# A change to a kernel

A Trainium2 kernel in Tile. Each change is traced through the code before it is run; then its result is given, and at the end why.

## The inputs

From the reference program:

~~~python
D_MODEL = 1024
BATCH = 1
SEQ = 512
DEPTH = 2
DEC_BATCH = 1
DEC_SEQ = 64
PAST_LEN = 256
CHUNK = 64
N_META = 16
D_RNN = D_MODEL
N_RNN_BLOCKS = 8
RNN_BLOCK = D_RNN // N_RNN_BLOCKS
CONV_W = 4
LRU_C = 8.0
N_HEADS = 8
HEAD_DIM = D_MODEL // (2 * N_HEADS)
V_DIM = 2 * HEAD_DIM
QK_W = N_HEADS * 2 * HEAD_DIM
D_ATT = N_HEADS * V_DIM
IN_COLS = 2 * D_RNN + 2 * QK_W + 2 * D_ATT + 2 * D_MODEL
Q_BLOCK = 128
ROPE_THETA = 10000.0
EPS = 1e-6
kernel_name = "hawk_diffattn_gated_stream_step"
F32 = jnp.float32
_drawn_inputs = setup_inputs
def setup_inputs(seed: int = 0) -> dict:
    key = jax.random.key(seed)
    ks = jax.random.split(key, 32)
    def nrm(k, shape, scale):
        return jax.random.normal(k, shape, F32) * scale
    u = jax.random.uniform(ks[12], (DEPTH, D_RNN), F32, 0.9, 0.999)
    return {
        "x_prompt": nrm(ks[0], (BATCH, SEQ, D_MODEL), 1.0),
        "x_sample": nrm(ks[1], (DEC_BATCH, DEC_SEQ, D_MODEL), 1.0),
        "cache_k": nrm(ks[2], (DEPTH, DEC_BATCH, PAST_LEN, N_HEADS, 2, HEAD_DIM), 1.0),
        "cache_v": nrm(ks[3], (DEPTH, DEC_BATCH, PAST_LEN, N_HEADS, V_DIM), 1.0),
        "state_conv": nrm(ks[4], (DEPTH, DEC_BATCH, CONV_W - 1, D_RNN), 1.0),
        "state_rnn": nrm(ks[5], (DEPTH, DEC_BATCH, D_RNN), 0.5),
        "meta_tokens": nrm(ks[6], (N_META, D_MODEL), 1.0),
        "norm_w": 1.0 + nrm(ks[7], (DEPTH, D_MODEL), 0.01),
        "w_in": nrm(ks[8], (DEPTH, D_MODEL, IN_COLS), D_MODEL ** -0.5),
        "conv_w": nrm(ks[9], (DEPTH, CONV_W, D_RNN), CONV_W ** -0.5),
        "conv_b": nrm(ks[10], (DEPTH, D_RNN), 0.01),
        "w_rg": nrm(ks[11], (DEPTH, N_RNN_BLOCKS, RNN_BLOCK, RNN_BLOCK), RNN_BLOCK ** -0.5),
        "b_rg": nrm(ks[13], (DEPTH, D_RNN), 0.01),
        "w_ig": nrm(ks[14], (DEPTH, N_RNN_BLOCKS, RNN_BLOCK, RNN_BLOCK), RNN_BLOCK ** -0.5),
        "b_ig": nrm(ks[15], (DEPTH, D_RNN), 0.01),
        "lru_lambda": jnp.log(u) - jnp.log1p(-u),
        "lambda_q1": nrm(ks[16], (DEPTH, HEAD_DIM), 0.1),
        "lambda_k1": nrm(ks[17], (DEPTH, HEAD_DIM), 0.1),
        "lambda_q2": nrm(ks[18], (DEPTH, HEAD_DIM), 0.1),
        "lambda_k2": nrm(ks[19], (DEPTH, HEAD_DIM), 0.1),
        "subln_w": 1.0 + nrm(ks[20], (DEPTH, V_DIM), 0.01),
        "w_proj_rnn": nrm(ks[21], (DEPTH, D_RNN, D_MODEL), D_RNN ** -0.5),
        "w_proj_att": nrm(ks[22], (DEPTH, D_ATT, D_MODEL), D_ATT ** -0.5),
        "w_out": nrm(ks[23], (DEPTH, D_MODEL, D_MODEL), D_MODEL ** -0.5),
        "final_norm_w": 1.0 + nrm(ks[24], (D_MODEL,), 0.01),
    }
def setup_inputs(seed=0):
    import zlib
    import numpy as np
    out = dict(_drawn_inputs(seed))
    spreads = {}
    factors = {'norm_w': 4.846,
     'b_rg': 8.0,
     'b_ig': 8.0,
     'lambda_q2': 2.682,
     'lambda_k2': 8.0,
     'subln_w': 8.0,
     'final_norm_w': 32.409,
     'cache_k': 8.0,
     'cache_v': 8.0,
     'conv_b': 4.622}
    for name, (base, spread) in spreads.items():
        noise = np.random.default_rng([zlib.crc32(name.encode()), seed]).standard_normal(out[name].shape)
        drawn = base * np.exp(spread * noise) if base else spread * noise
        out[name] = __import__('jax').numpy.asarray(drawn.astype(out[name].dtype))
    for name, factor in factors.items():
        out[name] = (out[name] * factor).astype(out[name].dtype)
    return out
~~~

## The kernel

This version passes the check below. Parts that the changes do not touch are left out, as marked.

~~~python
import math
from contextlib import ExitStack
import numpy as np
import concourse.bass as bass
import concourse.tile as tile
from concourse import mybir
from concourse._compat import with_exitstack
import concourse._compat as _compat
def _warn_once_fixed(msg, *args, **kwargs):
    kwargs.pop("level", None)
    pass
_compat.warn_once_per_call_stack = _warn_once_fixed
_compat.log.warn_once_per_call_stack = _warn_once_fixed
try:
    import concourse.bass as _b
    _b.log.warn_once_per_call_stack = _warn_once_fixed
except Exception:
    pass
FT = mybir.dt.float32
FR = mybir.dt.float32r
BF = mybir.dt.bfloat16
I32 = mybir.dt.int32
AF = mybir.ActivationFunctionType
OP = mybir.AluOpType
AX = mybir.AxisListType
D = 1024
DEPTH = 2
NS, NM, NF = 64, 16, 512
T = NS + NM + NF
PAST = 256
NH = 8
KT = 8
EPS = 1e-6
XR, ZR, QO, KO, VO, ZA, GR, GA = [i * 1024 for i in range(8)]
TW = 596
ARENA = 52
MASKED = -3.0e38
def f32(ap):
    return ap.bitcast(FT)
def type_segments(l, c0, n):
    bounds = ((0, 64, "S"), (64, 80, "M"), (80, T, "F")) if l == 0 else ((0, 16, "M"), (16, 80, "S"), (80, T, "F"))
    out = []
    for a, b, t in bounds:
        lo, hi = max(a, c0), min(b, c0 + n)
        if lo < hi:
            out.append((lo, hi - lo, t, lo - a))
    return out
CANON = {"S": 0, "M": 64, "F": 80}
def canon_segments(l, c0, n):
    if l == 0:
        return [(c0, n, c0)]
    return [(a, m, CANON[t] + i) for a, m, t, i in type_segments(l, c0, n)]
@with_exitstack
def tile_kernel(ctx, tc, I, O):
    nc = tc.nc
    V, S, P, PE, SY = nc.vector, nc.scalar, nc.gpsimd, nc.tensor, nc.sync
    ctx.enter_context(tc.manual_schedule())
    def pool(name, **kw):
        return tc.tile_pool(name=name, bufs=1, reuse_waits="tile", **kw)
# ... lines 60 to 63 left out
    dr = ctx.enter_context(tc.tile_pool(name="dr", bufs=1, space=bass.MemoryType.DRAM))
    ps = ctx.enter_context(pool("ps", space=bass.MemoryType.PSUM))
    def blk(name, dt=FT, w=T):
        return ar.tile([128, w], dt, name=name, tag="blk", bufs=ARENA)
    def ps_d():
        return ps.tile([128, 512], FT, name="pd", bufs=2)
    def ps_t():
        return ps.tile([128, 512], FT, name="pt", bufs=3)
    def ps_s():
        return ps.tile([128, 2, 512], FT, name="pss")
    def ps_o():
        return ps.tile([128, 512], FT, name="po")
    def small(name, n, dt=FT, bufs=2):
        return sm.tile([128, n], dt, name=name, bufs=bufs)
    seq, index = [], {}
    def add(key, *loads):
        index[key] = len(seq)
        seq.append(loads)
    def col(w, c):
        return w[:, c:c + 128].rearrange("(k p) c -> p k c", p=128)
    def order_rnn():
        return ["ga0", "ga1", "ga2", "ga3", "ga4", "ga5", "xr0", "zr0", "ga6", "xr1", "zr1", "ga7", "xr2", "zr2", "pa0",
                "xr3", "zr3", "pa1", "xr4", "zr4", "xr5", "zr5", "pa2", "xr6", "zr6", "xr7", "zr7", "pa3", "pa4",
                "pa5", "pa6", "pa7"]
    for l in range(DEPTH):
        win = I["w_in"][l]
        for h in range(NH):
            add((l, f"A{h}"), col(win, QO + 128 * h), col(win, KO + 128 * h))
            add((l, f"B{h}"))
            add((l, f"V{h}"), col(win, VO + 128 * h))
            add((l, f"Z{h}"), col(win, ZA + 128 * h))
        for nm in order_rnn():
            c = 128 * int(nm[2:])
            add((l, nm), col(I["w_proj_att"][l], c) if nm[:2] == "pa" else col(win, {"ga": GA, "xr": XR, "zr": ZR}[nm[:2]] + c))
        for j in range(KT):
            add((l, f"gr{j}"), col(win, GR + 128 * j))
# ... lines 100 to 106 left out
    def wdma(n):
        if n < len(seq):
            stg[n] = []
            for src in seq[n]:
                t = wp.tile([128, KT, 128], FT, name="stg", bufs=4)
                SY.dma_start(t, src)
                stg[n].append(t)
    def wparts(piece):
        n, q = divmod(piece, 2)
# ... lines 116 to 123 left out
        else:
            k = slice(4 * q, 4 * q + 4)
            yield stg[n][0][:, k], wt[n][0][:, k], wt[n][1][:, k]
    def whi(piece):
        n, q = divmod(piece, 2)
        if n < len(seq):
            if q == 0:
                wt[n] = [wp.tile([128, KT, 128], FR, name=x, bufs=3) for x in ("wh", "wl")]
            for src, hi, lo in wparts(piece):
                S.activation(hi, src, AF.Copy)
    def wlo(piece, E=V):
        if piece < 2 * len(seq):
            for src, hi, lo in wparts(piece):
                E.tensor_tensor(lo, src, f32(hi), op=OP.subtract)
    deferred = []
    def later(f):
        deferred.append(f)
    def flush():
        fs = deferred[:]
        deferred.clear()
        for f in fs:
            f()
    active = []
    def step():
        for g in list(active):
            try:
                next(g)
            except StopIteration:
                active.remove(g)
    upto = {}
    def ahead(f, last):
        for i in range(upto[f], last + 1):
            f(i)
        upto[f] = max(upto[f], last + 1)
    def dense(key, xs, evac, cols, hook=None, banks=(ps_d, ps_d)):
        n = index[key]
        single = len(cols) == 1
        ahead(wdma, n + 3 + single)
        wh, wl = wt[n]
        xh, xl = xs
        for hf, (c0, m) in enumerate(cols):
            p = banks[hf]()
            i = 0
            for k in range(KT):
                for a, b in ((wh, xh), (wh, xl), (wl, xh)):
                    PE.matmul(p[:, :m], a[:, k], b[k][:, c0:c0 + m], start=(i == 0), stop=(i == 23))
                    i += 1
            flush()
            if hook:
                hook(hf)
            evac(hf, c0, m, p)
            step()
            if single:
                ahead(whi, 2 * n + 5)
            ahead(wlo, 2 * n + (5 if single else hf + 3))
            ahead(whi, 2 * n + (6 if single else hf + 4))
        del wt[n]
    ALL = [(0, 296), (296, 296)]
    def live(l):
        return ALL if l == 0 else [(16, 288), (304, 288)]
    ident = cn.tile([128, 128], FT, name="ident")
    S.dma_start(ident, I["ident"])
    prm_in = blk("prm_in", w=256).rearrange("p (a b) -> p a b", a=2)
    def prow(c, r0, src, n, q=SY):
        q.dma_start(prm_in[r0:r0 + n, c, :], src)
    prow(0, 0, I["norm_w"].rearrange("l (j p) -> (l j) p", p=128), 16, S)
# ... lines 190 to 200 left out
    rc = cn.tile([128, T], FT, name="rc")
    rs = cn.tile([128, T], FT, name="rs")
    rb = cn.tile([128, T], FT, name="rb")
    def load_rope(l, q):
        for k, t in enumerate((rc, rs)):
            for c, n, src in canon_segments(l, 0, T):
                q.dma_start(t[:, c:c + n], I["rope"][k][:, src:src + n])
# ... lines 208 to 211 left out
    for i, nm in enumerate(("lambda_q1", "lambda_k1", "lambda_q2", "lambda_k2")):
# ... lines 213 to 223 left out
    ones = cn.tile([128, 128], FT, name="ones")
    V.memset(ones, 1.0)
    MAGIC = 0x5F3759DF
# ... lines 227 to 232 left out
        for _ in range(3):
# ... lines 234 to 241 left out
    TILES = [(80 + 128 * i, 128) for i in range(4)] + [(0, 80)]
    def rstd(ss, n=5, E=V):
        v = small("v5", 5)[:, :n]
        E.tensor_scalar(v, ss, 1.0 / D, EPS, op0=OP.mult, op1=OP.add)
        return rsqrt(v, n, E)
# ... lines 247 to 262 left out
    def set_rb(y, E=V):
        for t, (c, n) in enumerate(TILES):
            dg = sm.tile([128, 128], FT, name="dg", bufs=3)
            E.tensor_scalar(dg[:n, :n], ident[:n, :n], y[:n, t:t + 1], None, op0=OP.mult)
            p = ps_t()
            PE.matmul(p[:, :n], ones[:n, :], dg[:n, :n], start=True, stop=True)
            S.activation(rb[:, c:c + n], p[:, :n], AF.Copy)
        V.tensor_tensor(rc, rc, rb, op=OP.mult)
        V.tensor_tensor(rs, rs, rb, op=OP.mult)
    hsp = [dr.tile([KT, 128, T], FT, name=f"hsp{l}") for l in range(DEPTH)]
    prm = cn.tile([128, 2, 128], FT, name="prm")
    nw = cn.tile([128, 16], FT, name="nw")
    hb = cn.tile([128, 32], FT, name="hb")
    spc = cn.tile([128, 2, 16], FT, name="spc")
    lm = cn.tile([128, 8], FT, name="lm")
    msk = cn.tile([2, 416], BF, name="msk")
    def norm_w(l, j): return nw[:, 8 * l + j:8 * l + j + 1]
    def conv_w(l, k, j): return prm[:, 0, 16 + 32 * l + 8 * k + j:16 + 32 * l + 8 * k + j + 1]
    def conv_b(l, j): return prm[:, 0, 80 + 8 * l + j:80 + 8 * l + j + 1]
    def state_rnn(l, j): return prm[:, 1, 16 + 8 * l + j:16 + 8 * l + j + 1]
    def state_conv(l, k, j): return prm[:, 1, 32 + 24 * l + 8 * k + j:32 + 24 * l + 8 * k + j + 1]
    def half_brg(l, j): return hb[:, 8 * l + j:8 * l + j + 1]
    def half_big(l, j): return hb[:, 16 + 8 * l + j:16 + 8 * l + j + 1]
    def sp_m4(l, j): return spc[:, 0, 8 * l + j:8 * l + j + 1]
    def sp_p2(l, j): return spc[:, 1, 8 * l + j:8 * l + j + 1]
    def neg_lam(l): return lm[:, 4 + l:5 + l]
    def sub_w(l): return lm[:, 6 + l:7 + l]
    lam_init = [0.8 - 0.6 * math.exp(-0.3 * l) for l in range(DEPTH)]
    def parameter_steps():
        for _ in range(6):
# ... lines 293 to 312 left out
        for _ in range(8):
# ... lines 314 to 331 left out
        V.tensor_scalar(hb, prm[:, 0, 96:128], 0.5, None, op0=OP.mult)
    def split(x, c0=0, name="s"):
        hi, lo = blk(name + "h", FR), blk(name + "l", FR)
        S.activation(hi[:, c0:], x[:, c0:], AF.Copy)
        later(lambda: V.tensor_tensor(lo[:, c0:], x[:, c0:], f32(hi[:, c0:]), op=OP.subtract))
        return hi, lo
# ... lines 338 to 340 left out
    ss0 = cn.tile([128, 2, 5], FT, name="ss0")
# ... lines 342 to 348 left out
    def products(k, n):
        for u, hf, p in units:
            if u == n:
                c0, m = ALL[hf]
                for i, (a, b) in enumerate(((0, hwh), (0, hwl), (1, hwh))):
                    PE.matmul(p[:, :m], wt[n][a][:, k], b[k][:, c0:c0 + m], start=(k == 0 and i == 0),
                              stop=(k == KT - 1 and i == 2))
    def squares(g):
        for t, (c, n) in enumerate(TILES):
            if t < 3:
                S.activation(junk[0][:n], xt[t][g][:n], AF.Square, accum_out=ss0[:n, g, t:t + 1])
            else:
                V.scalar_tensor_tensor(junk[1][:n], xt[t][g][:n], 1.0, xt[t][g][:n], op0=OP.mult, op1=OP.mult,
                                       accum_out=ss0[:n, g, t:t + 1])
    def rows_to_channels(k):
        g, kk = divmod(k, 4)
        ks = slice(128 * kk, 128 * kk + 128)
        pa = ps_t()
        for t in range(4):
            PE.transpose(pa[:, 128 * t:128 * (t + 1)], xt[t][g][:, ks], ident)
        if kk == 0:
            pbs[g] = ps_o()
            for i in range(4):
                PE.transpose(pbs[g][:, 80 * i:80 * i + 80], xt[4][g][:80, 128 * i:128 * i + 128], ident[:80, :80])
        pb = pbs[g][:, 80 * kk:80 * kk + 80]
        hc = hcs[k]
        S.activation(hwh[k][:, 80:], pa, AF.Copy, scale=norm_w(0, k))
        S.activation(hwh[k][:, :80], pb, AF.Copy, scale=norm_w(0, k))
        if k % 2 == 0:
            V.tensor_copy(hc[:, 80:], pa)
            V.tensor_copy(hc[:, :80], pb)
        else:
            S.activation(hc[:, 80:], pa, AF.Copy)
            S.activation(hc[:, :80], pb, AF.Copy)
        V.scalar_tensor_tensor(hwl[k], hc, norm_w(0, k), f32(hwh[k]), op0=OP.mult, op1=OP.subtract)
    pbs = {}
    squares(0)
# ... lines 386 to 415 left out
    products(5, 0)
    products(6, 0)
    products(7, 0)
    set_rb(y0, P)
    for k in range(4, KT):
        products(k, 1)
    del wt[0], wt[1]
    wdma(4)
    upto.update({wdma: 5, wlo: 6, whi: 6})
    def head_steps(l, h, at, AM, VM, QF, KF, ck, cv, vT, zg, oa):
        nq_s = 80 if l == 0 else 64
        P.tensor_copy(VM[:, :, :NM], vT[:, 64:80].unsqueeze(1).to_broadcast([128, 4, NM]))
        kc = at.tile([128, PAST], FT, name="kc")
        pk = ps_o()
        for t in range(2):
            PE.transpose(pk[:, 128 * t:128 * (t + 1)], ck[:, t], ident)
        S.activation(kc, pk[:, :PAST], AF.Copy)
        yield
        ks = [at.tile([128, PAST + T], FR, name=f"ks{c}") for c in range(2)]
        qs = [blk(f"qs{c}", FR) for c in range(2)]
        ql = blk("ql", FR)
        a, b = slice(0, 64), slice(64, 128)
        def build(c):
            own, oth = (a, b) if c == 0 else (b, a)
            S.activation(ks[c][own, :PAST], kc[own], AF.Copy)
            S.activation(ks[c][own, PAST:], KF[own], AF.Copy)
            S.activation(qs[c][own], QF[own], AF.Copy)
            S.activation(qs[c][oth], QF[own], AF.Copy)
            def lows():
                V.tensor_tensor(ks[c][oth, :PAST], kc[own], f32(ks[c][own, :PAST]), op=OP.subtract)
                V.tensor_tensor(ks[c][oth, PAST:], KF[own], f32(ks[c][own, PAST:]), op=OP.subtract)
                V.tensor_tensor(ql[own], QF[own], f32(qs[c][own]), op=OP.subtract)
            later(lows)
        Z = at.tile([128, 2, 5], FT, name="Z", bufs=2)
        ss = at.tile([128, 5], FT, name="ss", bufs=2)
        P.memset(Z, 1.0)
        P.memset(ss, 1.0)
        AT, PT, pcs = {}, {}, {}
        def scores(p, slot, c, q0, nq, k0, n, mask):
            hi = a if c == 0 else b
            nn = max(n, 256)
            PE.matmul(p[:nq, slot, :nn], qs[c][:, q0:q0 + nq], ks[c][:, k0:k0 + nn], start=True, stop=False)
            if mask == "S":
                PE.matmul(p[:nq, slot, :n], msk[:, :80], msk[:, 80:80 + n], start=False, stop=False)
            PE.matmul(p[:nq, slot, :nn], ql[hi, q0:q0 + nq], ks[c][hi, k0:k0 + nn], start=False, stop=True)
        def combine(i, nq, n):
            rz = at.tile([128, 1], FT, name="rz", bufs=2)
            V.reciprocal(rz[:nq], Z[:nq, 1, i:i + 1])
            V.scalar_tensor_tensor(rz[:nq], rz[:nq], neg_lam(l)[:nq], Z[:nq, 0, i:i + 1], op0=OP.mult, op1=OP.mult)
            AT[i] = blk("AT")
            p0, p1 = pcs[i, 0], pcs[i, 1]
            m = NM if i < 4 else 0
            if m:
                V.scalar_tensor_tensor(AM[:, i, :m], p1[:, :m], rz, p0[:, :m], op0=OP.mult, op1=OP.add)
            V.scalar_tensor_tensor(AT[i][:nq, m:n], p1[:nq, m:n], rz[:nq], p0[:nq, m:n], op0=OP.mult, op1=OP.add)
        def S_step(i, c=None):
            if i < 4:
                q0, nq, k0, n, mask = 80 + 128 * i, 128, PAST + 64, 16 + 128 * (i + 1), "F"
            else:
                q0, nq, k0 = 0, nq_s, 0
                n, mask = (336, "S") if l == 0 else (320, None)
            p = ps_s()
            nm = at.tile([128, 2], FT, name="nm", bufs=2)
            if c is None:
                for cc in range(2):
                    scores(p, cc, cc, q0, nq, k0, n, mask)
                if mask == "F":
                    V.memset(p[:64, :, n - 64:n], MASKED)
                V.tensor_reduce(nm[:nq], p[:nq, :, :n], axis=AX.X, op=OP.max, negate=True)
                for cc in range(2):
                    pcs[i, cc] = blk("P")
                    S.activation(pcs[i, cc][:nq, :n], p[:nq, cc, :n], AF.Exp, bias=nm[:nq, cc:cc + 1],
                                 accum_out=Z[:nq, cc, i:i + 1])
                later(lambda: combine(i, nq, n))
            else:
                scores(p, 0, c, q0, nq, k0, 264, None)
                scores(p, 1, c, q0, nq, k0 + 264, 264, None)
                V.memset(p[:64, 1, 200:264], MASKED)
                V.tensor_reduce(nm[:, :1], p[:, :, :264], axis=AX.XY, op=OP.max, negate=True)
                pcs[i, c] = blk("P")
                S.activation(pcs[i, c][:, :528].rearrange("p (a b) -> p a b", a=2), p[:, :, :264], AF.Exp,
                             bias=nm[:, :1], accum_out=Z[:, c, i:i + 1])
                if c == 1:
                    later(lambda: combine(i, 128, 528))
        def T_step(i):
            t = PT[i] = at.tile([128, i + 1 if i < 4 else 3, 128], FT, name=f"PT{i}")
            A = AT[i]
            pa = ps_t()
            if i < 4:
                for j in range(i + 1):
                    PE.transpose(pa[:, 128 * j:128 * (j + 1)], A[:, 16 + 128 * j:144 + 128 * j], ident)
                S.activation(t.rearrange("p a b -> p (a b)"), pa[:, :128 * (i + 1)], AF.Copy)
            else:
                nq = nq_s
                for j in range(2):
                    PE.transpose(pa[:, 128 * j:128 * j + nq], A[:nq, 128 * j:128 * (j + 1)], ident[:nq, :nq])
                PE.transpose(pa[:nq, 256:256 + nq], A[:nq, 256:256 + nq], ident[:nq, :nq])
                pv = pa.rearrange("p (a b) -> p a b", b=128)
                S.activation(t[:, 0:2, :nq], pv[:, 0:2, :nq], AF.Copy)
                V.tensor_copy(t[:nq, 2, :nq], pv[:nq, 2, :nq])
        def PV_step(i, p):
            t, nq = PT[i], 128 if i < 4 else nq_s
            if i < 4:
                o, r = p[:, :128], slice(32 * i, 32 * i + NM)
                PE.matmul(o, PM[r], vm[r], start=True, stop=False)
                for j in range(i + 1):
                    PE.matmul(o, t[:, j], vt[:, j], start=False, stop=(j == i))
            else:
                for j in range(2):
                    PE.matmul(p[:nq, :128], t[:, j, :nq], cv[:, j], start=(j == 0), stop=False)
                PE.matmul(p[:nq, :128], t[:nq, 2, :nq], vt[:nq, 4], start=False, stop=True)
            V.tensor_copy(oraw[:nq, i], p[:nq, :128])
            sq = at.tile([128, 128], FT, name="sq")
            S.activation(sq[:nq], oraw[:nq, i], AF.Square, accum_out=ss[:nq, i:i + 1])
        build(0)
        yield
        build(1)
        yield
        kt = at.tile([128, 608], FT, name="kt")
        V.transpose(kt[:, 0:576], KF[:, 0:576])
        V.transpose(kt[:, 576:608], KF[:, 560:592])
        nk = O["new_k_prompt"][l, 0, :, h].rearrange("t c d -> t (c d)")
        ns = O["new_k_sample"][l, 0, :, h].rearrange("t c d -> t (c d)")
        for g in range(4):
            r, c = slice(32 * g, 32 * g + 32), slice(32 * g, 32 * g + 32)
            SY.dma_start(nk[0:512, c].rearrange("(b i) j -> i b j", i=32), kt[r, 64:576].rearrange("p (b j) -> p b j", j=32))
            SY.dma_start(ns[:, c].rearrange("(b i) j -> i b j", i=32), kt[r, 0:64].rearrange("p (b j) -> p b j", j=32))
            SY.dma_start(nk[496:528, c], kt[r, 576:608])
        S_step(3, 0)
        yield
        vt = at.tile([128, 5, 128], FT, name="vt")
        vm = at.tile([128, 128], FT, name="vm")
        pa = ps_t()
        for j in range(4):
            PE.transpose(pa[:, 128 * j:128 * (j + 1)], vT[:, 80 + 128 * j:208 + 128 * j], ident)
        pb = ps_t()
        PE.transpose(pb[:80, :128], vT[:, :80], ident)
        PE.transpose(pb[:, 128:256], VM.rearrange("p a b -> p (a b)"), ident)
        S.activation(vt[:, 0:4].rearrange("p a b -> p (a b)"), pa, AF.Copy)
        V.tensor_copy(vt[:80, 4], pb[:80, :128])
        V.tensor_copy(vm, pb[:, 128:256])
        nv = O["new_v_prompt"][l, 0, :, h, :]
        SY.dma_start(nv[16:].rearrange("(j p) e -> p j e", p=128), vt[:, 0:4])
        SY.dma_start(nv[:16], vm[:16])
        SY.dma_start(O["new_v_sample"][l, 0, :, h, :], vt[:64, 4])
        S_step(3, 1)
        yield
        S_step(2)
        yield
        oraw = at.tile([128, 5, 128], FT, name="oraw")
        S_step(1)
        T_step(3)
        yield
        S_step(0)
        T_step(2)
        yield
        S_step(4)
        T_step(1)
        yield
        T_step(0)
        PM = at.tile([128, 128], FT, name="PM")
        pm = ps_t()
        PE.transpose(pm[:, :128], AM.rearrange("p a b -> p (a b)"), ident)
        V.tensor_copy(PM, pm[:, :128])
        yield
        T_step(4)
        PV_step(3, ps_o())
        PV_step(2, ps_t())
        yield
        PV_step(1, ps_o())
        PV_step(0, ps_t())
        yield
        PV_step(4, ps_t())
        rz0 = at.tile([128, 5], FT, name="rz0", bufs=2)
        V.reciprocal(rz0, Z[:, 0])
        yield
        v = at.tile([128, 5], FT, name="vv", bufs=2)
        P.tensor_tensor(v, ss, rz0, op=OP.mult)
        P.tensor_tensor(v, v, rz0, op=OP.mult)
        P.tensor_scalar(v, v, 1.0 / 128, EPS, op0=OP.mult, op1=OP.add)
        y = rsqrt(v, 5, P)
        P.tensor_tensor(y, y, rz0, op=OP.mult)
        yield
        yield
        on = at.tile([128, 5, 128], FT, name="on")
        P.tensor_tensor(on[:, 0:4], oraw[:, 0:4], y[:, 0:4].unsqueeze(2).to_broadcast([128, 4, 128]), op=OP.mult)
        P.tensor_scalar(on[:nq_s, 4], oraw[:nq_s, 4], y[:nq_s, 4:5], None, op0=OP.mult)
        yield
        pa = ps_t()
        for i in range(4):
            PE.transpose(pa[:, 128 * i:128 * (i + 1)], on[:, i], ident)
        pb = ps_t()
        PE.transpose(pb[:, :nq_s], on[:nq_s, 4], ident[:nq_s, :nq_s])
        o = oa[h] = blk("oa")
        c0 = 0 if l == 0 else 16
        V.scalar_tensor_tensor(o[:, 80:], pa, sub_w(l), zg[:, 80:], op0=OP.mult, op1=OP.mult)
        V.scalar_tensor_tensor(o[:, c0:80], pb[:, :nq_s], sub_w(l), zg[:, c0:80], op0=OP.mult, op1=OP.mult)
    def head(l, h, at, AM, VM, hw, oa, hook, after):
        ck = at.tile([128, 2, 128], FT, name="ck", bufs=2)
        SY.dma_start(ck, I["cache_k"][l, 0, :, h].rearrange("(t p) c d -> p t (c d)", p=128))
        cv = at.tile([128, 2, 128], FT, name="cv", bufs=3)
        SY.dma_start(cv, I["cache_v"][l, 0, :, h, :].rearrange("(t p) e -> p t e", p=128))
        QF, KF, vT, zt, zg = [None] * 5
        t1, t2, t3, t4 = [None] * 4
        def evac_a(hf, c0, m, p):
            nonlocal t1, t4
            if hf == 0:
                t1, t4 = blk("t1"), blk("t4")
            for a, n, cc in canon_segments(l, c0, m):
                V.tensor_tensor(t1[:, cc:cc + n], p[:, a - c0:a - c0 + n], rc[:, a:a + n], op=OP.mult)
                V.tensor_tensor(t4[:, cc:cc + n], p[:, a - c0:a - c0 + n], rs[:, a:a + n], op=OP.mult)
        def evac_b(hf, c0, m, p):
            nonlocal t2, t3, QF, KF
            if hf == 0:
                t2, t3, QF, KF = blk("t2"), blk("t3"), blk("QF"), blk("KF")
            for a, n, cc in canon_segments(l, c0, m):
                V.tensor_tensor(t2[:, cc:cc + n], p[:, a - c0:a - c0 + n], rs[:, a:a + n], op=OP.mult)
                V.tensor_tensor(t3[:, cc:cc + n], p[:, a - c0:a - c0 + n], rc[:, a:a + n], op=OP.mult)
            cs = slice(c0, c0 + m)
            for g in range(4):
                dst, r0 = (QF, KF)[g // 2], 64 * (g % 2)
                rows = slice(32 * g, 32 * g + 32)
                P.tensor_tensor(dst[r0:r0 + 32, cs], t1[rows, cs], t2[rows, cs], op=OP.subtract)
                P.tensor_tensor(dst[r0 + 32:r0 + 64, cs], t3[rows, cs], t4[rows, cs], op=OP.add)
        def evac_v(hf, c0, m, p):
            nonlocal vT
            if hf == 0:
                vT = blk("vT")
            for a, n, cc in canon_segments(l, c0, m):
                V.tensor_tensor(vT[:, cc:cc + n], p[:, a - c0:a - c0 + n], rb[:, a:a + n], op=OP.mult)
        def evac_z(hf, c0, m, p):
            nonlocal zt, zg
            if hf == 0:
                zt, zg = blk("zt"), blk("zg")
            silu(zt, zg, c0, m, p)
        if l == 0 and h == 0:
            def evac_ab(hf):
                if hf == 0:
                    ahead(whi, 7)
                    ahead(wlo, 6)
                    active.append(parameter_steps())
                for i, (c0, m) in enumerate(ALL):
                    (evac_a, evac_b)[hf](i, c0, m, units[2 * hf + i][2])
            dense((l, f"V{h}"), hw, evac_v, ALL, evac_ab, (ps_o, ps_t))
            for k in range(KT):
                SY.dma_start(hsp[0][k], hcs[k])
            hcs.clear()
        elif hook:
            held = []
            def hold(hf, c0, m, p):
                held.append((hf, c0, m, p))
            def evac_ab(hf, c0, m, p):
                hold(hf, c0, m, p)
                if hf == 0:
                    after()
                    for x in held[:2]:
                        evac_a(*x)
                else:
                    for x in held[2:]:
                        evac_b(*x)
            dense((l, f"A{h}"), hw, hold, ALL, hook)
            two = ps_s()
            dense((l, f"B{h}"), hw, evac_ab, ALL, None, (lambda: two[:, 0], lambda: two[:, 1]))
            dense((l, f"V{h}"), hw, evac_v, ALL)
        else:
            dense((l, f"A{h}"), hw, evac_a, ALL)
            dense((l, f"B{h}"), hw, evac_b, ALL)
            dense((l, f"V{h}"), hw, evac_v, ALL)
        dense((l, f"Z{h}"), hw, evac_z, live(l))
        active.append(head_steps(l, h, at, AM, VM, QF, KF, ck, cv, vT, zg, oa))
    def silu(zt, zg, c0, m, p):
        cs = slice(c0, c0 + m)
        V.tensor_tensor(zt[:, cs], p[:, :m], rb[:, cs], op=OP.mult)
        S.activation(zg[:, cs], zt[:, cs], AF.Tanh, scale=0.5)
        later(lambda: V.scalar_tensor_tensor(zg[:, cs], zg[:, cs], 1.0, zt[:, cs], op0=OP.add, op1=OP.mult))
    def rnn_steps(l, j, xb, zg, orr, NSt, rp):
        def rblk(name, dt=FT):
            return rp.tile([128, TW], dt, name=name, tag="r", bufs=9)
        gw = rp.tile([128, 2, 128], FT, name="gw", bufs=2)
        SY.dma_start(gw[:, 0], I["w_rg"][l, j])
        SY.dma_start(gw[:, 1], I["w_ig"][l, j])
        xc = rblk("xc")
        P.tensor_scalar(xc, xb[:, 0:TW], conv_w(l, 0, j), conv_b(l, j), op0=OP.mult, op1=OP.add)
# ... lines 699 to 704 left out
        gh = rp.tile([128, 2, 128], FR, name="gh", bufs=2)
        gl = rp.tile([128, 2, 128], FR, name="gl", bufs=2)
        xh, xl = rblk("xh", FR), rblk("xl", FR)
        S.activation(xh, xc, AF.Copy)
        S.activation(gh, gw, AF.Copy)
        P.tensor_tensor(gl, gw, f32(gh), op=OP.subtract)
        yield
        V.tensor_tensor(xl, xc, f32(xh), op=OP.subtract)
        yield
        tg = []
        for g, bias in ((0, half_brg(l, j)), (1, half_big(l, j))):
            p = ps_s()
            for i, (w, x) in enumerate(((gh, xh), (gh, xl), (gl, xh))):
                for hf in range(2):
                    PE.matmul(p[:, hf, :298], w[:, g], x[:, 298 * hf:298 * hf + 298], start=(i == 0), stop=(i == 2))
            t = rblk(f"tg{g}")
            S.activation(t.rearrange("p (a b) -> p a b", a=2), p[:, :, :298], AF.Tanh, bias=bias, scale=0.5)
            tg.append(t)
            yield
        v, u = tg
        e, q, a = rblk("e"), rblk("q"), v
        S.activation(e, v, AF.Exp, bias=sp_m4(l, j), scale=sp_m4(l, j))
        S.activation(v, v, AF.Tanh, bias=sp_p2(l, j), scale=sp_p2(l, j))
        S.activation(q, v, AF.Sqrt)
        V.scalar_tensor_tensor(u, u, 1.0, xc, op0=OP.add, op1=OP.mult)
        yield
        V.scalar_tensor_tensor(a, e, 1.0, v, op0=OP.add, op1=OP.mult)
        P.tensor_scalar(a, a, -1.0, 1.0, op0=OP.mult, op1=OP.add)
        yield
        V.scalar_tensor_tensor(e, e, 1.0, q, op0=OP.add, op1=OP.mult)
        yield
        V.scalar_tensor_tensor(u, e, 0.5, u, op0=OP.mult, op1=OP.mult)
# ... lines 737 to 744 left out
        for c, n, t0 in (((0, 64, 531), (64, 528, 0)) if l == 0 else ((16, 64, 531), (80, 512, 16))):
            V.scalar_tensor_tensor(o[:, c:c + n], hs[:, t0:t0 + n], 0.5, zg[:, c:c + n], op0=OP.mult, op1=OP.mult)
    def split_steps(xs, out, c0, name, per=1):
        for i in range(KT):
            out[i] = split(xs[i], c0, name)
            xs[i] = None
            if i % per == per - 1:
                yield
    hw = (hwh, hwl)
    hook = after = None
    for l in range(DEPTH):
        last = l == DEPTH - 1
        lc0 = 0 if l == 0 else 16
        oa, orr = [None] * KT, [None] * KT
        oas, ors = [None] * KT, [None] * KT
        ats = ExitStack()
        at = ats.enter_context(pool(f"at{l}"))
        AM, VM = [at.tile([128, 4, 32], FT, name=x) for x in ("AM", "VM")]
        P.memset(AM, 0.0)
        P.memset(VM, 0.0)
        for h in range(NH):
            head(l, h, at, AM, VM, hw, oa, hook, after)
            hook = after = None
        tga = [None] * KT
        ready, rp, rps = [], None, ExitStack()
        NSt = None
        def chains():
            done, since = 0, 99
            while done < KT:
                since += 1
                if ready and since >= 4:
                    active.append(rnn_steps(l, *ready.pop(0), orr, NSt, rp))
                    done, since = done + 1, 0
                yield
        for nm in order_rnn():
            j = int(nm[2:])
            if nm.startswith("ga"):
                def evac(hf, c0, m, p):
                    if hf == 0:
                        tga[j] = blk("tg")
                    cs = slice(c0, c0 + m)
                    V.tensor_tensor(tga[j][:, cs], p[:, :m], rb[:, cs], op=OP.mult)
                    S.activation(tga[j][:, cs], tga[j][:, cs], AF.Tanh, scale=0.5)
                dense((l, nm), hw, evac, live(l))
            elif nm.startswith("pa"):
                if nm == "pa0":
                    assert all(x is not None for x in oas)
                    flush()
                    oax = ([x[0] for x in oas], [x[1] for x in oas])
                    oas = None
                def evac(hf, c0, m, p):
                    cs = slice(c0, c0 + m)
                    V.scalar_tensor_tensor(tga[j][:, cs], tga[j][:, cs], 1.0, p[:, :m], op0=OP.add, op1=OP.mult)
                dense((l, nm), oax, evac, live(l))
            elif nm.startswith("xr"):
                base = {"M": 3, "F": 19, "S": 534}
                xb = blk("xb", w=600)
# ... lines 802 to 805 left out
                def evac(hf, c0, m, p):
                    for a, n, ty, i in type_segments(l, c0, m):
                        V.tensor_tensor(xb[:, base[ty] + i:base[ty] + i + n], p[:, a - c0:a - c0 + n], rb[:, a:a + n],
                                        op=OP.mult)
                dense((l, nm), hw, evac, ALL)
            else:
                zt, zg = None, None
                def evac(hf, c0, m, p):
                    nonlocal_z(hf)
                    silu(zz[0], zz[1], c0, m, p)
                zz = [None, None]
                def nonlocal_z(hf):
                    if hf == 0:
                        zz[0], zz[1] = blk("zt"), blk("zg")
                dense((l, nm), hw, evac, live(l))
                ready.append((j, xb, zz[1]))
            if rp is None and not active:
                ats.close()
                rp = rps.enter_context(pool(f"rp{l}"))
                NSt = rp.tile([128, 2, 32], FT, name="NSt")
                active.append(chains())
                active.append(split_steps(oa, oas, lc0, "oa"))
        del oax
        def states_out():
            yield
            p = ps_t()
            PE.transpose(p[:64, :128], NSt.rearrange("p a b -> p (a b)"), ident)
            no = rp.tile([64, 128], FT, name="no")
            S.activation(no, p[:64, :128], AF.Copy)
            for t, nm in enumerate(("prompt", "sample")):
                SY.dma_start(O["new_conv_" + nm][l, 0].rearrange("k (j p) -> (k j) p", p=128), no[32 * t:32 * t + 24])
                SY.dma_start(O["new_rnn_" + nm][l, 0].rearrange("(j p) -> j p", p=128), no[32 * t + 24:32 * t + 32])
            rps.close()
        tgr = [None] * KT
        stage = 0
        for j in range(KT):
            def evac(hf, c0, m, p):
                if hf == 0:
                    tgr[j] = blk("tg")
                cs = slice(c0, c0 + m)
                V.tensor_tensor(tgr[j][:, cs], p[:, :m], rb[:, cs], op=OP.mult)
                S.activation(tgr[j][:, cs], tgr[j][:, cs], AF.Tanh, scale=0.5)
# ... lines 848 to 858 left out
            def evac(hf, c0, m, p):
                if hf == 0:
                    mh.append(blk("mh", FR))
                    ml.append(blk("ml", FR))
                cs = slice(c0, c0 + m)
                x, y = tgr[j], tga[j]
                V.scalar_tensor_tensor(x[:, cs], x[:, cs], 1.0, p[:, :m], op0=OP.add, op1=OP.mult)
                V.tensor_tensor(y[:, cs], x[:, cs], y[:, cs], op=OP.add)
                S.activation(mh[j][:, cs], y[:, cs], AF.Copy, scale=0.5)
                lo = (lambda y, hi, lo: lambda: V.scalar_tensor_tensor(lo, y, 0.5, f32(hi), op0=OP.mult, op1=OP.subtract))(
                    y[:, cs], mh[j][:, cs], ml[j][:, cs])
                later(lo)
# ... lines 871 to 876 left out
        def load_h(part, j):
            if j == KT:
                part, j = part + 1, 0
            if part < (2 if last else 1):
                hos[part, j] = blk("ho")
                c0, m = ((16, 320), (336, 256))[part] if last else (0, T)
                SY.dma_start(hos[part, j][:, c0:c0 + m], hsp[l][j][:, c0:c0 + m])
        load_h(0, 0)
        if not last:
# ... lines 886 to 914 left out
            yy, after = [], lambda: set_rb(yy[0])
            def hook(hf, acc=acc):
                if hf == 0:
                    yy.append(sums([acc], TILES))
        else:
            fin = ctx.enter_context(pool("fin"))
            Y = fin.tile([128, 5, D], FT, name="Y")
            fwr = fin.tile([8, 128], FT, name="fwr")
            SY.dma_start(fwr, I["final_norm_w"].rearrange("(j p) -> j p", p=128))
            fw = fin.tile([128, 8], FT, name="fw")
# ... lines 925 to 928 left out
            def to_tokens(j, x, tiles):
                p = ps_t()
                for i, (t, c) in enumerate(tiles):
                    n = 64 if t == 4 else 128
                    PE.transpose(p[:n, 128 * i:128 * (i + 1)], x[:, c:c + n], ident)
                t = tiles[0][0]
                S.activation(Y[:, t:t + 2, 128 * j:128 * (j + 1)], p[:, :256].rearrange("p (a b) -> p a b", b=128), AF.Copy)
                if len(tiles) == 3:
                    V.tensor_copy(Y[:64, 4, 128 * j:128 * (j + 1)], p[:64, 256:384])
            def token_step(j, x, tiles):
                to_tokens(j, x, tiles)
                yield
            def scale_out(t, y, i, E, q, c):
                n = 64 if t == 4 else 128
                if E is S:
                    S.activation(Y[:n, t, c], Y[:n, t, c], AF.Copy, scale=y[:n, i:i + 1])
                else:
                    E.tensor_scalar(Y[:n, t, c], Y[:n, t, c], y[:n, i:i + 1], None, op0=OP.mult)
                dst = O["y_prompt"][0, 128 * t:128 * (t + 1), c] if t < 4 else O["y_sample"][0][:, c]
                q.dma_start(dst, Y[:n, t, c])
            def first_out(xs, tiles):
                yield
                y = sums(xs, [(c, 64 if t == 4 else 128) for t, c in tiles])
                yield
                for i, (t, c) in enumerate(tiles):
                    scale_out(t, y, i, V, SY, slice(0, D))
                    yield
# ... lines 956 to 985 left out
_INS = ["x_prompt", "x_sample", "cache_k", "cache_v", "state_conv", "state_rnn", "meta_tokens", "norm_w", "w_in",
        "conv_w", "conv_b", "w_rg", "b_rg", "w_ig", "b_ig", "lru_lambda", "lambda_q1", "lambda_k1", "lambda_q2",
        "lambda_k2", "subln_w", "w_proj_rnn", "w_proj_att", "w_out", "final_norm_w"]
_OUTS = [("y_prompt", (1, 512, 1024)), ("y_sample", (1, 64, 1024)), ("new_k_prompt", (2, 1, 528, 8, 2, 64)),
# ... lines 990 to 992 left out
def _constants():
# ... lines 994 to 998 left out
    rope = np.stack([np.tile(np.cos(ang), (4, 1)), np.tile(np.sin(ang), (4, 1))]).astype(np.float32)
# ... lines 1000 to 1006 left out
def kernel(**inputs):
# ... lines 1008 to 1010 left out
    arrays, I, O = {}, {}, {}
    data = {name: np.ascontiguousarray(inputs[name]) for name in _INS}
    data.update(_constants())
    for name, a in data.items():
        arrays[f"in_{name}_dram"] = a
        I[name] = nc.dram_tensor(f"in_{name}_dram", a.shape, mybir.dt.from_np(a.dtype), kind="ExternalInput").ap()
    for name, shape in _OUTS:
        O[name] = nc.dram_tensor(f"out_{name}_dram", shape, FT, kind="ExternalOutput").ap()
# ... lines 1019 to 1023 left out
~~~

## The check

Each version is built for the chip and then run in the instruction-level simulator with its race detector on. The run must end, and the outputs must be finite and agree with the reference within bounds. A version can fail by a data race, a semaphore race, a deadlock, NaN or inf, wrong values, a read of memory that it has not written, or a refusal by the build. The simulator fills memory that was never written with NaN and refuses most reads of bytes that still belong to an earlier tile. Tile gives a tile its slot at its first write; tiles of one tag take their slots in the order in which the code first writes them, while other ready work may be reordered; a deadlock over slots is found when the kernel is built. The race detector takes semaphore waits and drains, with what follows from them, as order. Queue order serves between TensorE's matmuls and transposes, except in the row-tile case below; on another engine it does not order a compute instruction's write after an earlier compute instruction's read, whatever the distance. It also counts as data races, when nothing orders them, two engines on one PSUM bank and 32-partition quadrant, reads included; two matmuls from different row tiles of one tiling mode into one bank and quadrant; and two Pool instructions in which different Q7 cores both read or both write the same 16 partitions, the cores being counted from each operand's start partition. A wait on an engine's compute instruction covers its earlier compute instructions. Most reads of SBUF or PSUM bytes last written under another tensor's name are refused, padding included.

## Change 1, to the kernel above

~~~diff
--- before.py
+++ after.py
@@ -422,14 +422,22 @@
     del wt[0], wt[1]
     wdma(4)
     upto.update({wdma: 5, wlo: 6, whi: 6})
-    def head_steps(l, h, at, AM, VM, QF, KF, ck, cv, vT, zg, oa):
+    def blocked(x):
+        t = blk("bt", w=608)
+        V.transpose(t[:, :x.shape[1]], x)
+        return t
+    def blocks_out(t, b0, b1, dst):
+        for g in range(4):
+            r = slice(32 * g, 32 * g + 32)
+            SY.dma_start(dst[:, r].rearrange("(b i) j -> i b j", i=32),
+                         t[r, 32 * b0:32 * b1].rearrange("p (b j) -> p b j", j=32))
+    def tail_out(t, b, dst):
+        for g in range(4):
+            SY.dma_start(dst[:, 32 * g:32 * g + 32], t[32 * g:32 * g + 16, 32 * b:32 * b + 32])
+    def head_steps(l, h, at, AM, QF, KF, ck, cv, vT, zg, oa):
         nq_s = 80 if l == 0 else 64
-        P.tensor_copy(VM[:, :, :NM], vT[:, 64:80].unsqueeze(1).to_broadcast([128, 4, NM]))
         kc = at.tile([128, PAST], FT, name="kc")
-        pk = ps_o()
-        for t in range(2):
-            PE.transpose(pk[:, 128 * t:128 * (t + 1)], ck[:, t], ident)
-        S.activation(kc, pk[:, :PAST], AF.Copy)
+        V.transpose(kc, ck.rearrange("p b j -> p (b j)"))
         yield
         ks = [at.tile([128, PAST + T], FR, name=f"ks{c}") for c in range(2)]
         qs = [blk(f"qs{c}", FR) for c in range(2)]
@@ -438,12 +446,12 @@
         def build(c):
             own, oth = (a, b) if c == 0 else (b, a)
             S.activation(ks[c][own, :PAST], kc[own], AF.Copy)
-            S.activation(ks[c][own, PAST:], KF[own], AF.Copy)
+            S.activation(ks[c][own, PAST:], KF[own, :T], AF.Copy)
             S.activation(qs[c][own], QF[own], AF.Copy)
             S.activation(qs[c][oth], QF[own], AF.Copy)
             def lows():
                 V.tensor_tensor(ks[c][oth, :PAST], kc[own], f32(ks[c][own, :PAST]), op=OP.subtract)
-                V.tensor_tensor(ks[c][oth, PAST:], KF[own], f32(ks[c][own, PAST:]), op=OP.subtract)
+                V.tensor_tensor(ks[c][oth, PAST:], KF[own, :T], f32(ks[c][own, PAST:]), op=OP.subtract)
                 V.tensor_tensor(ql[own], QF[own], f32(qs[c][own]), op=OP.subtract)
             later(lows)
         Z = at.tile([128, 2, 5], FT, name="Z", bufs=2)
@@ -531,52 +539,46 @@
         yield
         build(1)
         yield
-        kt = at.tile([128, 608], FT, name="kt")
-        V.transpose(kt[:, 0:576], KF[:, 0:576])
-        V.transpose(kt[:, 576:608], KF[:, 560:592])
-        nk = O["new_k_prompt"][l, 0, :, h].rearrange("t c d -> t (c d)")
-        ns = O["new_k_sample"][l, 0, :, h].rearrange("t c d -> t (c d)")
-        for g in range(4):
-            r, c = slice(32 * g, 32 * g + 32), slice(32 * g, 32 * g + 32)
-            SY.dma_start(nk[0:512, c].rearrange("(b i) j -> i b j", i=32), kt[r, 64:576].rearrange("p (b j) -> p b j", j=32))
-            SY.dma_start(ns[:, c].rearrange("(b i) j -> i b j", i=32), kt[r, 0:64].rearrange("p (b j) -> p b j", j=32))
-            SY.dma_start(nk[496:528, c], kt[r, 576:608])
         S_step(3, 0)
         yield
+        S_step(3, 1)
+        vb = blocked(vT)
+        vd = dr.tile([608, 128], FT, name=f"vd{l}{h}")
+        blocks_out(vb, 0, 19, vd)
         vt = at.tile([128, 5, 128], FT, name="vt")
         vm = at.tile([128, 128], FT, name="vm")
-        pa = ps_t()
-        for j in range(4):
-            PE.transpose(pa[:, 128 * j:128 * (j + 1)], vT[:, 80 + 128 * j:208 + 128 * j], ident)
-        pb = ps_t()
-        PE.transpose(pb[:80, :128], vT[:, :80], ident)
-        PE.transpose(pb[:, 128:256], VM.rearrange("p a b -> p (a b)"), ident)
-        S.activation(vt[:, 0:4].rearrange("p a b -> p (a b)"), pa, AF.Copy)
-        V.tensor_copy(vt[:80, 4], pb[:80, :128])
-        V.tensor_copy(vm, pb[:, 128:256])
+        SY.dma_start(vt[:, 0:4], vd[80:T].rearrange("(j p) e -> p j e", p=128))
+        SY.dma_start(vt[:80, 4], vd[:80])
+        SY.dma_start(vm.rearrange("(i r) e -> i r e", r=32)[:, :NM], vd[64:80].unsqueeze(0).to_broadcast([4, NM, 128]))
+        yield
+        S_step(2)
+        kt = blocked(KF)
+        nk = O["new_k_prompt"][l, 0, :, h].rearrange("t c d -> t (c d)")
+        blocks_out(kt, 0, 2, O["new_k_sample"][l, 0, :, h].rearrange("t c d -> t (c d)"))
+        blocks_out(kt, 2, 18, nk[:512])
+        tail_out(kt, 18, nk[512:])
+        yield
+        oraw = at.tile([128, 5, 128], FT, name="oraw")
+        P.memset(oraw[64:, 4], 0.0)
+        S_step(1)
+        T_step(3)
+        yield
+        S_step(0)
+        T_step(2)
+        yield
+        S_step(4)
+        T_step(1)
+        yield
         nv = O["new_v_prompt"][l, 0, :, h, :]
         SY.dma_start(nv[16:].rearrange("(j p) e -> p j e", p=128), vt[:, 0:4])
         SY.dma_start(nv[:16], vm[:16])
         SY.dma_start(O["new_v_sample"][l, 0, :, h, :], vt[:64, 4])
-        S_step(3, 1)
-        yield
-        S_step(2)
-        yield
-        oraw = at.tile([128, 5, 128], FT, name="oraw")
-        S_step(1)
-        T_step(3)
-        yield
-        S_step(0)
-        T_step(2)
-        yield
-        S_step(4)
-        T_step(1)
-        yield
         T_step(0)
         PM = at.tile([128, 128], FT, name="PM")
-        pm = ps_t()
-        PE.transpose(pm[:, :128], AM.rearrange("p a b -> p (a b)"), ident)
-        V.tensor_copy(PM, pm[:, :128])
+        pm = at.tile([128, 4, 32], FT, name="pm")
+        V.transpose(pm.rearrange("p a b -> p (a b)"), AM.rearrange("p a b -> p (a b)"))
+        for g in range(4):
+            SY.dma_start(PM.rearrange("(i r) q -> r i q", r=32)[:NM, :, 32 * g:32 * g + 32], pm[32 * g:32 * g + NM])
         yield
         T_step(4)
         PV_step(3, ps_o())
@@ -597,22 +599,30 @@
         P.tensor_tensor(y, y, rz0, op=OP.mult)
         yield
         yield
-        on = at.tile([128, 5, 128], FT, name="on")
+        on = oraw
         P.tensor_tensor(on[:, 0:4], oraw[:, 0:4], y[:, 0:4].unsqueeze(2).to_broadcast([128, 4, 128]), op=OP.mult)
         P.tensor_scalar(on[:nq_s, 4], oraw[:nq_s, 4], y[:nq_s, 4:5], None, op0=OP.mult)
         yield
-        pa = ps_t()
-        for i in range(4):
-            PE.transpose(pa[:, 128 * i:128 * (i + 1)], on[:, i], ident)
-        pb = ps_t()
-        PE.transpose(pb[:, :nq_s], on[:nq_s, 4], ident[:nq_s, :nq_s])
+        ob = at.tile([128, 20, 32], FT, name="ob")
+        V.transpose(ob.rearrange("p a b -> p (a b)"), on.rearrange("p a b -> p (a b)"))
+        od = dr.tile([32, 20, 4, 32], FT, name=f"od{l}{h}")
+        oc = at.tile([128, 640], FT, name="oc")
+        for g in range(4):
+            SY.dma_start(od[:, :, g], ob[32 * g:32 * g + 32])
+        for g in range(4):
+            SY.dma_start(oc[32 * g:32 * g + 32].rearrange("r (i t) -> r i t", t=128),
+                         od.rearrange("r (i a) q t -> r i a (q t)", a=4)[:, :, g])
+        yield
+        yield
         o = oa[h] = blk("oa")
         c0 = 0 if l == 0 else 16
-        V.scalar_tensor_tensor(o[:, 80:], pa, sub_w(l), zg[:, 80:], op0=OP.mult, op1=OP.mult)
-        V.scalar_tensor_tensor(o[:, c0:80], pb[:, :nq_s], sub_w(l), zg[:, c0:80], op0=OP.mult, op1=OP.mult)
-    def head(l, h, at, AM, VM, hw, oa, hook, after):
-        ck = at.tile([128, 2, 128], FT, name="ck", bufs=2)
-        SY.dma_start(ck, I["cache_k"][l, 0, :, h].rearrange("(t p) c d -> p t (c d)", p=128))
+        V.scalar_tensor_tensor(o[:, 80:], oc[:, :512], sub_w(l), zg[:, 80:], op0=OP.mult, op1=OP.mult)
+        V.scalar_tensor_tensor(o[:, c0:80], oc[:, 512:512 + nq_s], sub_w(l), zg[:, c0:80], op0=OP.mult, op1=OP.mult)
+    def head(l, h, at, AM, hw, oa, hook, after):
+        ck = at.tile([128, 8, 32], FT, name="ck", bufs=2)
+        kin = I["cache_k"][l, 0, :, h].rearrange("(b i) c d -> i b (c d)", i=32)
+        for g in range(4):
+            SY.dma_start(ck[32 * g:32 * g + 32], kin[:, :, 32 * g:32 * g + 32])
         cv = at.tile([128, 2, 128], FT, name="cv", bufs=3)
         SY.dma_start(cv, I["cache_v"][l, 0, :, h, :].rearrange("(t p) e -> p t e", p=128))
         QF, KF, vT, zt, zg = [None] * 5
@@ -627,7 +637,8 @@
         def evac_b(hf, c0, m, p):
             nonlocal t2, t3, QF, KF
             if hf == 0:
-                t2, t3, QF, KF = blk("t2"), blk("t3"), blk("QF"), blk("KF")
+                t2, t3, QF, KF = blk("t2"), blk("t3"), blk("QF"), blk("KF", w=608)
+                P.memset(KF[:, T:], 0.0)
             for a, n, cc in canon_segments(l, c0, m):
                 V.tensor_tensor(t2[:, cc:cc + n], p[:, a - c0:a - c0 + n], rs[:, a:a + n], op=OP.mult)
                 V.tensor_tensor(t3[:, cc:cc + n], p[:, a - c0:a - c0 + n], rc[:, a:a + n], op=OP.mult)
@@ -640,7 +651,8 @@
         def evac_v(hf, c0, m, p):
             nonlocal vT
             if hf == 0:
-                vT = blk("vT")
+                vT = blk("vT", w=608)
+                P.memset(vT[:, T:], 0.0)
             for a, n, cc in canon_segments(l, c0, m):
                 V.tensor_tensor(vT[:, cc:cc + n], p[:, a - c0:a - c0 + n], rb[:, a:a + n], op=OP.mult)
         def evac_z(hf, c0, m, p):
@@ -682,7 +694,7 @@
             dense((l, f"B{h}"), hw, evac_b, ALL)
             dense((l, f"V{h}"), hw, evac_v, ALL)
         dense((l, f"Z{h}"), hw, evac_z, live(l))
-        active.append(head_steps(l, h, at, AM, VM, QF, KF, ck, cv, vT, zg, oa))
+        active.append(head_steps(l, h, at, AM, QF, KF, ck, cv, vT, zg, oa))
     def silu(zt, zg, c0, m, p):
         cs = slice(c0, c0 + m)
         V.tensor_tensor(zt[:, cs], p[:, :m], rb[:, cs], op=OP.mult)
@@ -759,11 +771,10 @@
         oas, ors = [None] * KT, [None] * KT
         ats = ExitStack()
         at = ats.enter_context(pool(f"at{l}"))
-        AM, VM = [at.tile([128, 4, 32], FT, name=x) for x in ("AM", "VM")]
+        AM = at.tile([128, 4, 32], FT, name="AM")
         P.memset(AM, 0.0)
-        P.memset(VM, 0.0)
         for h in range(NH):
-            head(l, h, at, AM, VM, hw, oa, hook, after)
+            head(l, h, at, AM, hw, oa, hook, after)
             hook = after = None
         tga = [None] * KT
         ready, rp, rps = [], None, ExitStack()
~~~

### Trace

1. The hunks in order.
 - New helpers `blocked` (arena slot `bt`, 608 columns, one VectorE transpose), `blocks_out` and `tail_out` (SY DMAs). `VM` leaves `head_steps`. `kc` comes from a VectorE transpose of `ck` in place of two PE transposes through `ps_o`.
 - `build` reads `KF[own, :T]`, since KF widens to 608.
 - The old `kt` goes. `S_step(3, 1)` moves to the front of its segment. V is transposed to `vb`, written to DRAM tile `vd`, and read back into `vt` and `vm`. K is transposed in the `S_step(2)` segment. `oraw` gains `P.memset(oraw[64:, 4], 0.0)`. `nv` stores move to the `T_step(0)` segment. `PM` is built from `pm` by four DMAs.
 - `on = oraw`. New `ob`, `oc` and DRAM tile `od`, plus two yields before `o`.
 - `ck` becomes [128, 8, 32] with four loads.
 - `KF` and `vT` get w=608 and Pool memsets of columns 592 to 607.
 - `VM` is dropped from the layer setup.

2. Is `kc` right? The DVE transposes 32x32 blocks. `ck[32g+i, b, j]` holds token 32b+i, channel 32g+j. After the transpose, `kc[32g+j, 32b+i]` holds the same value, so channels are partitions and tokens columns over 8*32 = 256. All four groups load before it is read. Closed by `kin[:, :, 32 * g:32 * g + 32]`.

3. Are the K outputs right? `t[32g+i, 32b+j]` = KF[32g+j, 32b+i], and `blocks_out` sends it to row 32b+i, column 32g+j. Blocks 0 and 1 are the sample's 64 tokens. Blocks 2 to 17 are columns 64 to 575, which are 512 rows of `nk[:512]`. Block 18 covers 576 to 607, and `tail_out` takes 16 rows, 576 to 591, into `nk[512:]`, which has 16 rows. The transpose reads columns 592 to 607, written by `P.memset(KF[:, T:], 0.0)` under KF's own name. The rest is filled by `cs` of 296 + 296. Closed.

4. Is `vd` complete? Nineteen blocks give 608 rows, all four channel groups. `vd[80:T]` is 512 rows, `vd[:80]` is 80, and `vd[64:80]` is the meta block. Each name `vd{l}{h}` is distinct, and Tile tracks the write-then-read. V's padding is memset too. Right data.

5. `vm.rearrange("(i r) e -> i r e", r=32)[:, :NM]` has partitions in two dimensions: i steps 32 partitions, r steps one. The `PM` destination "(i r) q -> r i q" is similar. The Trainium skill's DMA page says that an SBUF-side pattern whose non-leading dimension steps whole partitions builds and runs but mis-addresses on silicon. With the flat reading, rows 32i to 32i+15 are filled, exactly what `PM[r], vm[r]` reads. Which reading the simulator takes is not settled by the printed lines, so a wrong-value or unwritten-read fault remains possible here.

6. Is the `PM` content right under the flat reading? `pm[32g+m, i, q]` = AM[32g+q, i, m]. It goes to PM row 32i+m, column 32g+q. This equals the old full transpose on the rows that are read. Closed.

7. Is the output transpose right? `ob[32g+r, 4i+a, t]` = on[32g+t, i, 32a+r], with g the token group and a the channel group. `od[r, 4i+a, g, t]` receives it. The second loop puts `od[r, i, a, (q t)]` in `oc[32a+r, i, 128 tokens]`. Thus `oc[:, :512]` is the four F tiles, and 512 to 591 the last one. Rows of `oraw[:, 4]` from 80 (or 64 in layer 1) up are covered by the memset of 64 to 127; rows 64 to 79 are overwritten in layer 0 by `PV_step(4, ...)`. No unwritten byte.

8. Space: kt 2432, VM 512 and on 2560 leave; ob 2560, oc 2560 and pm 512 arrive, so +128 bytes. The arena's largest tile was 600 columns and is now 608, 52 * 32 = 1664 bytes more. The total cannot be formed; growth is small.

9. Do lifetimes of the single-buffered `at` tiles still fit across heads? `dense` calls `step()` once per half, and `ALL` and `live(l)` both have two halves. A, B, V and Z make 8 steps per head, so head h+1 runs 8 segments behind head h, and in `active` head h goes first. Segments now: 1 kc, 2 and 3 builds, 4 S_step(3,0), 5 S_step(3,1) with vt, 6 S_step(2), 7 oraw with memset, 8 S_step(0), 9 S_step(4), 10 PM, 11 PV 3 and 2, 12 PV 1 and 0, 13 PV 4, 14 v and y, 15 empty, 16 `on`, 17 `ob`, 18 empty, 19 `o`.

10. `vt`: first written in segment 5, last read by PE in segment 13. Head h+1's segment 5 coincides with head h's segment 13, and head h's runs first. It just fits. `vm` ends at 12 and `PM` starts at 10 and ends at 12. `PT3` is 7 to 11. `ob` and `oc` start at 17 and end at 17 and 19; the next head starts them at 25. These close.

11. `oraw`: before the change its first write was `V.tensor_copy(oraw[:nq, i], ...)` in segment 11, its last read was the `on` computation in segment 16, and the next head's first write was at 19. Now the first write is `P.memset(oraw[64:, 4], 0.0)` in segment 7, and with `on = oraw` the last access is `V.transpose(ob..., on...)` in segment 17. Head h+1's segment 7 is head h's segment 15. The pool has `bufs=1`, and `oraw` asks for no more.

12. First trip: head 0 is appended after Z0. Its segments 1 to 8 run during head 1, and 9 to 16 during head 2. Head 1's segment 7 comes at the first half of Z2, the step of head 0's segment 15. The Pool memset for head 1's `oraw` needs the slot that head 0's tile holds until its transpose. That transpose needs `P.tensor_tensor(on[:, 0:4], ...)` and the `P.tensor_scalar` after it, which are traced one step later on Pool, behind the memset. Pool waits for VectorE, which waits for Pool: a cycle.

13. Could reordering avoid it? The kernel enters `tc.manual_schedule()`, and step 10's exact fit of `vt` shows that code order is relied upon. Head 0's two multiplications are not first writes, so a scheduler free to pass them over the memset might escape, but a manual schedule gives no reason to expect that.

14. Arena: `bt` twice per head and two more segments of `zg` add pressure to 52 slots. This is a second possible slot cycle, not needed for the finding.

15. Ranking: the `oraw` slot cycle is met on the first pair of overlapping heads in code order and is found at build, before any value is computed. The two-partition-dimension DMAs would appear only in simulation, unless a builder check refuses them. The forecast is a deadlock over the `oraw` slot.

Verdict before the run: it deadlocks (chance of passing: 9 in 100).

### Result

The version deadlocked.

~~~text
DeadlockException: Deadlock detected!
Tile oraw_1553 (needed by I-1554, InstMemset from kernel.py::562) is waiting for a slot of tag 'oraw' (without tag= or offset=, a tile's tag is its name) of pool 'at0' (bufs=1); all of that tag's slots are held by oraw_1001.
If the tiles on a line above must be live at the same time, raise bufs= for their tag or give some of them another tag.
  line 1030, in kernel: with tile.TileContext(nc) as tc:
~~~

## Trying a fix

Steps 11 and 12 found it: `oraw_1553`, first written by the memset I-1554, waits for the one `oraw` slot of `at0`, which `oraw_1001` keeps until the later transpose into `ob`. The first write has to come back to the `PV_step(3, ...)` segment. VectorE takes the padding memsets, away from Pool's core overlaps.

~~~diff
--- before.py
+++ after.py
@@ -560,5 +560,4 @@
         yield
         oraw = at.tile([128, 5, 128], FT, name="oraw")
-        P.memset(oraw[64:, 4], 0.0)
         S_step(1)
         T_step(3)
@@ -582,4 +581,5 @@
         yield
         T_step(4)
+        V.memset(oraw[64:, 4], 0.0)
         PV_step(3, ps_o())
         PV_step(2, ps_t())
@@ -639,5 +639,5 @@
             if hf == 0:
                 t2, t3, QF, KF = blk("t2"), blk("t3"), blk("QF"), blk("KF", w=608)
-                P.memset(KF[:, T:], 0.0)
+                V.memset(KF[:, T:], 0.0)
             for a, n, cc in canon_segments(l, c0, m):
                 V.tensor_tensor(t2[:, cc:cc + n], p[:, a - c0:a - c0 + n], rs[:, a:a + n], op=OP.mult)
@@ -653,5 +653,5 @@
             if hf == 0:
                 vT = blk("vT", w=608)
-                P.memset(vT[:, T:], 0.0)
+                V.memset(vT[:, T:], 0.0)
             for a, n, cc in canon_segments(l, c0, m):
                 V.tensor_tensor(vT[:, cc:cc + n], p[:, a - c0:a - c0 + n], rb[:, a:a + n], op=OP.mult)
~~~

The next head's segment 11 meets this head's segment 19, after the transpose in 17, so one `oraw` slot suffices and no space is added. `split_steps` starts after `xr1` and gets exactly the eight steps it needs before `pa0`. Left open are the 52 arena slots under two `bt` tiles per head, and the DMAs into `vm` and `PM` that put partitions in two dimensions. A pass is more likely than not. Chance of passing: 66 in 100.

The patched version was refused by the build.

~~~text
ValueError: I-1195: the build refuses the DMA traced at kernel.py:580. Dim 1 of its destination access pattern on PM_1192, [[128, 16], [4096, 4], [1, 32]] ([step, count] in elements), steps 32 partitions, but only dim 0's step may select partitions of SB. Step partitions in dim 0 only: reorder the other side of the copy instead, or issue one DMA for each step of dim 1.
  line 1032, in kernel: r = run(nc, [arrays], core_ids=[0])
~~~

### A second try, on top of the first

The first fault is gone: no slot deadlock is reported, and a fault that it hid now shows. The build refuses I-1195, a DMA into `PM_1192`. `PM.rearrange("(i r) q -> r i q", r=32)[:NM, ...]` gives [[128, 16], [4096, 4], [1, 32]]: a row is 128 elements, so dim 1 steps 4096 / 128 = 32 partitions, and only dim 0 may select partitions. Step 5 had named the pattern without deciding it. The `vm` load has the same slip the other way round: dim 0 steps 32 partitions and dim 1 steps one. Partition blocks 32 rows apart cannot be one such destination, so, with `PM` still filled straight from `pm`, a repair needs one DMA for each `i`: four for `vm`, and sixteen for `PM` over `g` and `i`, each filling 16 consecutive partitions.

~~~diff
--- before.py
+++ after.py
@@ -550,5 +550,6 @@
         SY.dma_start(vt[:, 0:4], vd[80:T].rearrange("(j p) e -> p j e", p=128))
         SY.dma_start(vt[:80, 4], vd[:80])
-        SY.dma_start(vm.rearrange("(i r) e -> i r e", r=32)[:, :NM], vd[64:80].unsqueeze(0).to_broadcast([4, NM, 128]))
+        for i in range(4):
+            SY.dma_start(vm[32 * i:32 * i + NM], vd[64:80])
         yield
         S_step(2)
@@ -578,5 +579,6 @@
         V.transpose(pm.rearrange("p a b -> p (a b)"), AM.rearrange("p a b -> p (a b)"))
         for g in range(4):
-            SY.dma_start(PM.rearrange("(i r) q -> r i q", r=32)[:NM, :, 32 * g:32 * g + 32], pm[32 * g:32 * g + NM])
+            for i in range(4):
+                SY.dma_start(PM[32 * i:32 * i + NM, 32 * g:32 * g + 32], pm[32 * g:32 * g + NM, i])
         yield
         T_step(4)
~~~

Both destinations now step partitions in dim 0 alone, and the bytes are those of step 6: row 32i+m, columns 32g to 32g+31, and for `vm` the 16 meta rows in each block. The other SBUF sides of the new DMAs keep the partition first. Each head issues 15 more DMAs, 12 for `PM` and 3 for `vm`, with no new tile. What remains is the simulation itself: a race or wrong values hidden until now. Chance of passing: 80 in 100.

The patched version passed the check.

The passing run confirms the move of the `oraw` memset together with one DMA per block; the patched version was not run on a chip. The patch cures both faults. It gives up the Pool memsets of `KF` and `vT`, which no run showed to be at fault. "a repair needs one DMA for each `i`" is too strong for `vm`: one DMA of `vd[64:96]`, broadcast to four blocks, might fill all 128 partitions, which was not run. No message names the `vm` load. "The first write has to come back to the `PV_step(3, ...)` segment" is too strong as well: by the count of step 10, a first write in segment 9 would meet the earlier head's transpose in segment 17, which the code writes first, so one slot would still do.

## Why change 1 failed

The rule is in the description of the check: a slot is taken at first write, not at `at.tile(...)`. In the passing kernel the `oraw = at.tile(...)` line stood in segment 7 harmlessly, because the copy in segment 11 was the first write.

The second rule is the build's: an SBUF operand's partitions come from dim 0 alone. Before the change, PE transposes filled `PM` and `vm` whole.

On a chip. The build stops while the instructions are being ordered, so no program exists and nothing reaches a chip.

The trace in hindsight. The forecast was right, and by the real cause. Steps 9, 11 and 12 decided it. Step 13 rests on a guess about how `tc.manual_schedule()` orders work; the message settles that no reordering escaped.

Step 5's doubt was justified, but its outcome was neither of the two that it named: the build refused the `PM` pattern, as the exception in step 15 allowed. The flat reading of step 6 therefore never came to a run in that form, though the patched version writes the same rows and passes. Step 14's arena doubt is answered for the patched version, which keeps the `bt` tiles and builds without a slot cycle.

To carry over. When an initialising write such as a memset is added to a single-buffered tile in software-pipelined code, count the slot's life from that write to the last access and compare it with the step distance to the next user. Check also whether the last access, or any work that it needs, is queued behind the new write: here the last access was on VectorE, and the multiplications that it needs were behind the memset on Pool. On the SBUF side of a DMA, check that dim 0 alone steps partitions.
